# A change to a kernel

A Trainium2 kernel in Tile for eight cores. Each change is traced through the code before it is run; then its result is given, and at the end why.

## The inputs

From the reference program:

~~~python
D_MODEL = 2048
BATCH = 1
SEQ = 512
DEPTH = 1
GRID_W = 64
R_HEADS = 16
R_HEAD_DIM = 64
R_WIDTH = R_HEADS * R_HEAD_DIM
DECAY_LORA = 64
ICLR_LORA = 64
A_Q_HEADS = 16
A_KV_HEADS = 4
A_HEAD_DIM = 64
A_GROUP = A_Q_HEADS // A_KV_HEADS
A_WIDTH = A_Q_HEADS * A_HEAD_DIM
A_KV_WIDTH = A_KV_HEADS * A_HEAD_DIM
AXIS_DIM = A_HEAD_DIM // 2
Q_BLOCK = 128
ROPE_THETA = 10000.0
N_BRANCHES = 2
NORM_EPS = 1e-6
GN_EPS = 64e-5
SHIFT_SIZES = (R_WIDTH, R_WIDTH, R_WIDTH, 2 * DECAY_LORA, 2 * ICLR_LORA)
SHIFT_WIDTH = 3 * R_WIDTH + 2 * DECAY_LORA + 2 * ICLR_LORA
REST_SIZES = (R_WIDTH, A_WIDTH, A_KV_WIDTH, A_KV_WIDTH, A_WIDTH, N_BRANCHES * D_MODEL)
D_IN = SHIFT_WIDTH + 2 * R_WIDTH // 2 * 1 + 2 * A_WIDTH + 2 * A_KV_WIDTH + N_BRANCHES * D_MODEL - R_WIDTH + R_WIDTH // 1 * 0
kernel_name = "hybrid_rwkv7_axial_gqa_gated_block"
_first_inputs = setup_float32
_narrow_inputs = setup_float32
~~~

The reference program's inputs, by name, type and shape, before any split over the cores:

~~~text
x: bfloat16 [1, 512, 2048]
norm_g: bfloat16 [1, 2048]
w_in: bfloat16 [1, 2048, 11008]
shift_mu: bfloat16 [1, 2, 3328]
w0: bfloat16 [1, 2, 1024]
w_up: bfloat16 [1, 2, 64, 1024]
a0: bfloat16 [1, 2, 1024]
a_up: bfloat16 [1, 2, 64, 1024]
k_k: bfloat16 [1, 1024]
k_a: bfloat16 [1, 1024]
r_k: bfloat16 [1, 1024]
gn_w: bfloat16 [1, 1024]
gn_b: bfloat16 [1, 1024]
q_norm_g: bfloat16 [1, 64]
k_norm_g: bfloat16 [1, 64]
w_branch_rwkv: bfloat16 [1, 1024, 2048]
w_branch_attn: bfloat16 [1, 1024, 2048]
w_out: bfloat16 [1, 2048, 2048]
final_norm_g: bfloat16 [2048]
~~~

## The kernel

This version passes the check below. Parts that the changes do not touch are left out, as marked.

~~~python
from contextlib import ExitStack, nullcontext
import numpy as np
import ml_dtypes
import concourse.bass as bass
import concourse.tile as tile
from concourse import mybir
from concourse.libnrt import PhysicalAddress
from concourse.masks import make_identity
from concourse.kernels.custom_comms.operand import get_peer_info
from concourse.replica_groups import logical_to_physical_core_id
BF = mybir.dt.bfloat16
F32 = mybir.dt.float32
U16 = mybir.dt.uint16
ACT = mybir.ActivationFunctionType
ALU = mybir.AluOpType
AX = mybir.AxisListType
ALL = ("core_a", "core_b", "hbm")
GROUPS = [list(range(8))]
T, D, KT = 512, 2048, 16
NC4 = 12
KDEC = float(np.exp(-0.5))
def input_shard_spec():
# ... lines 23 to 36 left out
    }
def _constants():
    p = np.arange(128)
    ident = np.eye(128)
    blockones = (p[:, None] // 64 == p[None, :] // 64).astype(np.float64)
    center = ident - blockones / 64.0
    perm = np.zeros((128, 128))
# ... lines 44 to 47 left out
    dup = low * (p[:, None] == p[None, :] % 64)
    dperm = np.concatenate([perm[:, 0:64], perm[:, 0:64]], axis=1) * low
    ones64 = low * np.ones((128, 128))
# ... lines 51 to 54 left out
        before = (q[:, None] < f[None, :]) if d == 0 else (q[:, None] > f[None, :])
        upto = before | (q[:, None] == f[None, :])
        after = (q[:, None] > f[None, :]) if d == 0 else (q[:, None] < f[None, :])
# ... lines 58 to 68 left out
def kernel(tc, ins, outs):
    nc = tc.nc
    V, A, G, PE, SP = nc.vector, nc.scalar, nc.gpsimd, nc.tensor, nc.sync
# ... lines 72 to 78 left out
    with stack:
        sb = stack.enter_context(tc.sbuf_pool(name="sb", bufs=1))
# ... lines 81 to 83 left out
        ptp = stack.enter_context(tc.psum_pool(name="ptp", bufs=1))
        def S(shape, name, dt=BF, tag=None, bufs=None):
            if tag is None:
                return sb.tile(shape, dt, name=name)
            return sb.tile(shape, dt, name=name, tag=tag, bufs=bufs)
        def aux(shape, dt=F32):
            return axp.tile(shape, dt, name="aux", tag="aux")
        def mmt():
            return mmp.tile([128, T], F32, name="mm", tag="mm")
        def att(shape, dt=F32):
            return atp.tile(shape, dt, name="att", tag="att")
# ... lines 95 to 102 left out
        ET = mybir.EngineType
        phase1 = ExitStack()
        phase1.enter_context(tc.manual_schedule(engines={ET.SP, ET.PE, ET.Activation, ET.DVE}))
        def after(bi, other):
            tc.add_manual_dep(bi.ins, getattr(other, "ins", other).name, mybir.DependencyInfo(
                mybir.DependencyClass.Sync, mybir.DependencyReason.DATA), reason="dma order")
# ... lines 109 to 111 left out
        gate = [None]
        def loadw(name, parts, eng=SP):
            n = sum(c for _, c in parts)
            t = S([128, KT, n], name, tag="c4", bufs=NC4)
            o = 0
            for col, c in parts:
                bi = eng.dma_start(out=t[:, :, o:o + c],
                                   in_=w_in[0, :, bass.ds(col, c)].rearrange("(k p) c -> p k c", p=128))
                if gate[0] is not None:
                    after(bi, gate[0])
                o += c
            return t
        def load2(name, rows, nk=KT, eng=SP):
            ts = []
            for i in range(nk // 8):
                t = S([128, 8, 256], f"{name}{i}", tag="c4", bufs=NC4)
                bi = eng.dma_start(out=t[:], in_=rows[i * 1024:(i + 1) * 1024].rearrange("(k p) c -> p k c", p=128))
                if gate[0] is not None:
                    after(bi, gate[0])
                ts.append(t)
            return ts
# ... lines 133 to 136 left out
        A.dma_start(out=xw[64:65, :], in_=x[0, bass.ds((pid * 64 + (T - 1)) % T, 1), :])
        A.dma_start(out=xw[65:66, :], in_=x[0, bass.ds((pid * 64 + 64) % T, 1), :])
# ... lines 139 to 145 left out
        G.dma_start(out=prow2[0:2, :], in_=ins["w0"][0])
        G.dma_start(out=prow2[2:4, :], in_=ins["a0"][0])
        for i, nm in enumerate(["k_k", "k_a", "r_k", "gn_w", "gn_b"]):
            G.dma_start(out=prow2[4 + i:5 + i, :], in_=ins[nm][0:1, :])
        for j, nm in enumerate(["q_norm_g", "k_norm_g"]):
            G.dma_start(out=prow2[9 + j:10 + j, :].rearrange("o (e c) -> o e c", e=2),
                        in_=ins[nm][0:1, :].unsqueeze(1).to_broadcast([1, 2, 64]))
        G.dma_start(out=upw[:, 0, :], in_=ins["w_up"][0].rearrange("d r c -> (d r) c"))
        G.dma_start(out=upw[:, 1, :], in_=ins["a_up"][0].rearrange("d r c -> (d r) c"))
        epsx = S([128, 1], "epsx", F32)
# ... lines 156 to 187 left out
        NQ = 4
        hq = [S([128, 8, KT // NQ, 64], f"hq{i}") for i in range(NQ)]
# ... lines 190 to 192 left out
        PAT = "R p f -> S p R f"
        cc1 = phase1.enter_context(tc.collective(replica_groups=GROUPS, shared_outs=[t[:] for t in hq + [lall, oa_all] + or_all], sems=NQ + 4))
        for q in range(NQ):
            kq = KT // NQ
            cc1.remote_dma_broadcast_einops(hq[q][:].rearrange("p r k t -> p r (k t)"),
                                            hown[:, q * kq:(q + 1) * kq, :].rearrange("p k t -> p (k t)"),
                                            remote_sem=cc1.sems[q], repeat=PAT)
            cc1.wait_inc(cc1.sems[q], 16, acquire=[hq[q][:]])
        gate[0] = cc1.last_trigger
        w_r = loadw("w_r", [(pid * 128, 128)])
        def proj(ps, w, r0=0, nr=8, c0_=0, cn=128, run=1):
            for k in range(KT):
                wk = w[k // 8][:, k % 8, c0_:c0_ + cn] if isinstance(w, list) else w[:, k, c0_:c0_ + cn]
                with tc.high_priority() if k % run else nullcontext():
                    PE.matmul(ps.rearrange("p (r t) -> p r t", t=64), wk, hq[k // kq][:, r0:r0 + nr, k % kq, :],
                              start=(k == 0), stop=(k == KT - 1))
# ... lines 209 to 217 left out
        par = S([128, 21], "par", F32)
        pp = att([128, 10], BF)
        PE.transpose(pp[:], prow[:], ident0[0:10, 0:10])
        V.tensor_copy(par[:, 0:10], pp[:])
        def pc(i):
            return par[:, i:i + 1]
        c0 = S([128, 5], "c0", F32)
# ... lines 225 to 242 left out
        ident, blockones, center, perm = (cb[:, i * 128:(i + 1) * 128] for i in range(4))
        dup, dperm, ones64 = (cb[:, i * 128:(i + 1) * 128] for i in range(4, 7))
# ... lines 245 to 255 left out
        rb, kb, vb = shb
        v3 = lambda t: t[:].rearrange("p (n t) -> p n t", t=64)
        def shift(j, ps):
            A.activation(sh[j][:], ps[:], ACT.Copy, scale=c0[:, j:j + 1])
            V.scalar_tensor_tensor(sh[j][:, 1:T], ps[:, 0:T - 1], pc(j), sh[j][:, 1:T], ALU.mult, ALU.add)
            V.scalar_tensor_tensor(shb[j][:, 0:T - 1], ps[:, 1:T], pc(3 + j), sh[j][:, 0:T - 1], ALU.mult, ALU.add)
            V.tensor_copy(shb[j][:, T - 1:T], sh[j][:, T - 1:T])
        lws, thas, cums, E1, e2s, ar, bt, kt_, keff = [], [], [], [], [], [], [], [], []
# ... lines 264 to 272 left out
        qg8 = S([128, 1], "qg8", F32)
# ... lines 274 to 288 left out
        w_q = loadw("w_q", [(pid * 128 + 4352, 128)])
        kvh = pid // 2
        w_kv = loadw("w_kv", [(kvh * 64 + 5376, 64), (kvh * 64 + 5632, 64)])
        cs = S([128, 2 * T], "cs", F32, tag="PTc", bufs=1)
        after(SP.dma_start(out=cs[:], in_=cs_d[:, :]), gate[0])
        cosT, sinT = cs[:, 0:T], cs[:, T:2 * T]
# ... lines 295 to 305 left out
        inv = [S([128, T], f"inv{i}", F32, tag="f2", bufs=8) for i in range(3)]
# ... lines 307 to 353 left out
        w_zr = loadw("w_zr", [(pid * 128 + 3328, 128)])
        w_za = loadw("w_za", [(pid * 128 + 5888, 128)])
        w_ga = load2("w_ga", w_in[0, :, bass.ds(pid * 256 + 8960, 256)])
        w_gr = load2("w_gr", w_in[0, :, bass.ds(pid * 256 + 6912, 256)])
# ... lines 358 to 361 left out
        after(SP.dma_start(out=xo[:], in_=x[0, :, bass.ds(pid * 256, 256)].rearrange("(i p) c -> p i c", p=128)), gate[0])
        gf = S([128, 256], "gf")
        after(SP.dma_start(out=gf[:], in_=ins["final_norm_g"][:].unsqueeze(0).to_broadcast([128, 256])), gate[0])
        vt = S([128, 4, 128], "vt")
        RW = [S([128, 2, 2, 4, 2, 64], f"RW{d}", tag="rw4", bufs=4) for d in range(2)]
        RH = [t[:, 0] for t in RW]
        WUs = [t[:, 1] for t in RW]
        btt = [S([128, 4, 128], f"btt{d}") for d in range(2)]
        ktt = [S([128, 4, 128], f"ktt{d}") for d in range(2)]
        def tr4(srcs):
            p_ = aux([128, 4, 128], BF)
            for b in range(4):
                PE.transpose(p_[:, b, :], srcs(b), ident)
            return p_
        O_loc = S([128, 8, 64], "oloc", F32)
        Rp = [S([128, 8, 64], f"Rp{d}") for d in range(2)]
        PTm = [S([128, 8, 64], f"PTm{d}") for d in range(2)]
        Qh = [S([128, 8, 64], f"Qh{d}", F32) for d in range(2)]
        units = [(h, b, cp) for b in range(4) for cp in range(2) for h in range(2)]
        dunits = [(h, b, cp) for h in range(2) for b in range(4) for cp in range(2)]
        AM, KM, NM, XT = [], [], [], []
        for d in range(2):
            ar_d, bt_d, kt_d = ar[d], bt[d], kt_[d]
            AK = S([128, 2, 2, 4, 2, 64], f"AK{d}", tag="rw4", bufs=4)
            AM_d, KM_d = AK[:, 0], AK[:, 1]
            N_d = S([128, 2, 4, 64], f"N{d}", tag=f"P{d}", bufs=2)
            hs = lambda h: slice(64 * h, 64 * h + 64)
            pBA = [aux([128, 4, 2, 64]) for _ in range(2)]
            for h, b, cp in units:
                n = 2 * b + cp
# ... lines 392 to 395 left out
            pAB = [aux([128, 4, 64]) for _ in range(2)]
# ... lines 397 to 399 left out
            for h in range(2):
                V.tensor_tensor(N_d[:, h], pAB[h][:], maskN[d].unsqueeze(1).to_broadcast([128, 4, 64]), ALU.mult)
            pKA = [aux([128, 4, 2, 64]) for _ in range(2)]
            for h, b, cp in units:
# ... lines 404 to 410 left out
            p_ = tr4(lambda b: ar_d[:, 0, 2 * b:2 * b + 2, :].rearrange("p n t -> p (n t)"))
            A.copy(RH[d][:, :, :, 0, :].rearrange("p h b k -> p b h k"), p_[:].rearrange("p b (h k) -> p b h k", h=2))
            p_ = tr4(lambda b: bt_d[:, b * 128:(b + 1) * 128])
            A.copy(btt[d][:], p_[:])
            p_ = tr4(lambda b: kt_d[:, b * 128:(b + 1) * 128])
            A.copy(ktt[d][:], p_[:])
# ... lines 417 to 419 left out
        p_ = tr4(lambda b: vb[:, b * 128:(b + 1) * 128])
        A.copy(vt[:], p_[:])
        hs = lambda h: slice(64 * h, 64 * h + 64)
        cur = []
        for d in range(2):
# ... lines 425 to 427 left out
            cur.append((NM[d][:], AM[d][:, :, :, 0, :], X0))
        for j in range(5):
            for d in range(2):
                Pc, PTc, Xc = cur[d]
                pP = aux([128, 2, 4, 64])
                for h, b, cp in dunits:
                    PE.matmul(pP[hs(cp), h, b, :], PTc[hs(cp), h, b, :], Pc[hs(cp), h, b, :], start=True, stop=True)
                Pn = S([128, 2, 4, 64], f"P{d}_{j}", tag=f"P{d}", bufs=2)
                A.copy(Pn[:], pP[:])
                PTn = None
                if j < 4:
                    pPT = aux([128, 2, 4, 64])
                    for h, b, cp in dunits:
                        PE.matmul(pPT[hs(cp), h, b, :], Pc[hs(cp), h, b, :], PTc[hs(cp), h, b, :], start=True, stop=True)
                    PTn_t = S([128, 2, 4, 64], f"PT{d}_{j}", tag=f"PT{d}", bufs=2)
                    (A.copy if d == 0 else V.tensor_copy)(PTn_t[:], pPT[:])
                    PTn = PTn_t[:]
                pX = aux([128, 2, 4, 64])
                for h, b, cp in dunits:
                    PE.matmul(pX[hs(cp), h, b, :], Pn[hs(cp), h, b, :], Xc[hs(cp), h, b, :], start=True, stop=True)
                Xn = S([128, 2, 4, 64], f"X{d}_{j + 1}", tag=f"X{d}", bufs=2)
                V.tensor_tensor(Xn[:], pX[:], Xc[:], ALU.add)
                cur[d] = (Pn[:], PTn, Xn)
# ... lines 451 to 455 left out
        Sst = [S([128, 8, 64], f"Sst{d}") for d in range(2)]
# ... lines 457 to 467 left out
        pair = lambda t: t.rearrange("p (b c) t -> p b c t", c=2)
        Dcs = []
        for d in range(2):
            WU = WUs[d]
# ... lines 472 to 482 left out
        orders = [list(range(8)), list(range(7, -1, -1))]
        Ol_v = pair(O_loc[:])
        for d in range(2):
            WU = WUs[d]
# ... lines 487 to 502 left out
            last_s = V.tensor_copy(Sst[d][:, orders[d][1], :], Qh[d][:, orders[d][0], :])
        for i in range(1, 7):
            pS = aux([128, 2, 64])
            with tc.issue_after(last_s.ins):
                for d in range(2):
                    n = orders[d][i]
                    for h in range(2):
                        PE.matmul(pS[hs(h), d, :], PTm[d][hs(h), n, :], Sst[d][hs(h), n, :], start=True, stop=True)
            for d in range(2):
                n, nx = orders[d][i], orders[d][i + 1]
                dcol = 64 if d == 0 else 0
                last_s = V.scalar_tensor_tensor(Sst[d][:, nx, :], pS[:, d, :], E1[d][:, n, dcol:dcol + 1], Qh[d][:, n, :], ALU.mult, ALU.add)
        kes = S([128, T], "kes", tag="b1", bufs=8)
        G.tensor_tensor(kes[:], keff[0][:], keff[1][:], ALU.add)
        G.tensor_tensor(kes[:], kes[:], rb[:], ALU.mult)
        rkb = S([128, 128], "rkb")
        G.tensor_scalar(rkb[:], blockones, pc(16), None, ALU.mult)
        pcf = aux([128, T])
        PE.matmul(pcf[:], rkb[:], kes[:], start=True, stop=True)
        cvb = S([128, T], "cvb", F32)
        V.tensor_tensor(cvb[:], pcf[:], vb[:], ALU.mult)
        V.tensor_scalar(cvb[:], cvb[:], pc(18), None, ALU.add)
        ps_q = mmt()
        proj(ps_q[:], w_q, run=8)
        qg = S([128, T], "qg", tag="b1", bufs=8)
        qsq = S([128, T], "qsq", tag="b1", bufs=8)
        A.activation(qsq[:], ps_q[:], ACT.Square)
        A.activation(qg[:], ps_q[:], ACT.Copy, scale=qg8[:])
        ps_kv = mmt()
        proj(ps_kv[:], w_kv, run=8)
        kg = S([128, T], "kg", tag="b1", bufs=8)
        ksq = S([128, T], "ksq", tag="b1", bufs=8)
        va = S([128, T], "va")
        A.activation(ksq[:], ps_kv[:], ACT.Square)
        A.activation(kg[:], ps_kv[:], ACT.Copy, scale=par[:, 20:21])
        V.tensor_copy(va[:], ps_kv[:])
        for i, (lhs, sq) in ((1, (blockones, qsq)), (2, (ones64, ksq))):
            p_ = att([128, T])
            PE.matmul(p_[:], lhs, sq[:], start=True, stop=True)
            A.activation(inv[i][:], p_[:], ACT.Ln, scale=1.0 / 64, bias=epsx[:])
            A.activation(inv[i][:], inv[i][:], ACT.Exp, scale=-0.5)
        rot = []
        for i, (lhs1, lhs2, src, nm) in enumerate(((None, perm, qg, "q"), (dup, dperm, kg, "k"))):
            t1 = S([128, T], f"rt1{nm}", F32, tag="f2", bufs=8)
            t2 = S([128, T], f"rt2{nm}", F32, tag="f2", bufs=8)
            ro = S([128, T], f"ro{nm}", tag=None if nm == "q" else "b1", bufs=8)
            if lhs1 is None:
                G.tensor_tensor(t1[:], src[:], cosT, ALU.mult)
            else:
                p1 = att([128, T])
                PE.matmul(p1[:], lhs1, src[:], start=True, stop=True)
                V.tensor_tensor(t1[:], p1[:], cosT, ALU.mult)
            p2 = att([128, T])
            PE.matmul(p2[:], lhs2, src[:], start=True, stop=True)
            V.tensor_tensor(t2[:], p2[:], sinT, ALU.mult)
            G.tensor_tensor(t1[:], t1[:], t2[:], ALU.add)
            G.tensor_tensor(ro[:], t1[:], inv[1 + i][:], ALU.mult)
            rot.append(ro)
        qr, kr = rot
        kz = []
        for e in range(2):
            z_ = S([128, T], f"kz{e}")
            V.tensor_scalar(z_[:], kr[:], blockones[:, 64 * e:64 * e + 1], None, ALU.mult)
            kz.append(z_)
        vat = S([128, 4, 64], "vat")
        pv = att([128, 4, 128], BF)
        for c in range(4):
            PE.transpose(pv[:, c, :], va[:, c * 128:(c + 1) * 128], ident)
        V.tensor_copy(vat[:], pv[:, :, 64:128])
        PT = S([128, 2, 4, T], "PT", tag="PTc", bufs=1)
        def score(i):
            qt, e = i // 2, i % 2
            psc = att([128, T])
            PE.matmul(psc[:], qr[:, qt * 128:(qt + 1) * 128], kz[e][:], start=True, stop=True)
            return psc
        psc_next = score(0)
        for i in range(8):
            qt, e = i // 2, i % 2
            psc = psc_next
            nm = sb.tile([128, 1], F32, name=f"nm{i}")
            V.tensor_reduce(nm[:], psc[:], AX.X, ALU.max, negate=True)
            pe_ = S([128, T], f"pe{i}", tag="pe", bufs=3)
            sm = sb.tile([128, 1], F32, name=f"sm{i}")
            A.activation(pe_[:], psc[:], ACT.Exp, bias=nm[:], accum_out=sm[:])
            if i < 7:
                psc_next = score(i + 1)
            V.reciprocal(sm[:], sm[:])
            V.tensor_scalar(pe_[:], pe_[:], sm[:], None, ALU.mult)
            if e == 0:
                p_ = ptp.tile([128, 2, 4, 128], BF, name="pt", tag="pt")
            for c in range(4):
                PE.transpose(p_[:, e, c, :], pe_[:, c * 128:(c + 1) * 128], ident)
            (A.copy if e else V.tensor_copy)(PT[:, e, :, qt * 128:(qt + 1) * 128], p_[:, e])
        silu = []
        for nm, w in (("r", w_zr), ("a", w_za)):
            ps = mmt()
            proj(ps[:], w, run=4)
            th = S([128, T], "th" + nm, tag="b1", bufs=8)
            z = S([128, T], "z" + nm, tag="b1", bufs=8)
            s_ = S([128, T], "s" + nm)
            last_th = A.activation(th[:], ps[:], ACT.Tanh, scale=0.5)
            V.tensor_scalar(z[:], ps[:], 0.5, None, ALU.mult)
            V.scalar_tensor_tensor(s_[:], th[:], 1.0, z[:], ALU.add, ALU.mult)
            silu.append(s_)
        szr, sza = silu
        after(A.preload_act_table_set("natural_log_exp_and_others"), last_th)
# ... lines 609 to 616 left out
        po = att([128, T])
# ... lines 618 to 620 left out
        oa = S([128, T], "oa", tag="b1", bufs=8)
        V.tensor_tensor(oa[:], po[:], sza[:], ALU.mult)
# ... lines 623 to 626 left out
        xsq = S([128, T], "xsq", tag="b1", bufs=8)
        A.activation(xsq[:], pcn[:], ACT.Square)
        pvr = aux([128, T])
        pvr_mm = PE.matmul(pvr[:], blockones, xsq[:], start=True, stop=True)
        grs = S([128, T], "grs", F32, tag="f2", bufs=8)
        A.activation(grs[:], pvr[:], ACT.Ln, scale=1.0 / 64, bias=epsgn[:])
        gn_exp = A.activation(grs[:], grs[:], ACT.Exp, scale=-0.5)
        gnv = S([128, T], "gnv", F32, tag="f2", bufs=8)
        V.tensor_tensor(gnv[:], pcn[:], grs[:], ALU.mult)
        V.scalar_tensor_tensor(gnv[:], gnv[:], pc(17), cvb[:], ALU.mult, ALU.add)
        orr = S([128, T], "orr", tag="b1", bufs=8)
        V.tensor_tensor(orr[:], gnv[:], szr[:], ALU.mult)
# ... lines 639 to 641 left out
        W2 = 258
# ... lines 643 to 646 left out
        cc2 = stack.enter_context(tc.collective(replica_groups=GROUPS, shared_outs=[t[:] for t in mg_all + yall], sems=8))
        def gather2(i, dst, src):
            cc2.remote_dma_broadcast_einops(dst, src, remote_sem=cc2.sems[i], repeat=PAT)
            cc2.wait_inc(cc2.sems[i], 16, acquire=[dst])
        def to_root(i, dst, src):
            with tc.high_priority():
                for arm in tc.SwitchCoreId([mybir.EngineType.Pool], n=128):
                    rank = arm.logical % 8
                    chip = [PhysicalAddress.from_phys(logical_to_physical_core_id(arm.logical - rank + r, arm.node_id_4)) for r in range(8)]
                    peers = [get_peer_info(c, chip[0]) for c in chip]
                    me = peers[rank]
                    cc2.remote_dma(dst[:, rank, :], src, remote_sem=cc2.sems[i], pid=me.peer_pid, routing_id=me.peer_routing_id, dma_engine_mask=me.peer_dma_mask)
                    if rank == 0:
                        cc2.wait_inc(cc2.sems[i], sum(bin(p.peer_dma_mask).count("1") for p in peers), acquire=[dst])
        def gates(hf):
            out_ = []
            for nm, w in (("a", w_ga), ("r", w_gr)):
                ps = mmt()
                for m in range(2):
                    proj(ps[:, m * 256:(m + 1) * 256], w, 4 * hf, 4, c0_=m * 128, run=4)
                g_ = S([128, 2, 256], f"g{nm}{hf}")
                A.copy(g_[:], ps[:].rearrange("p (m t) -> p m t", m=2))
                with tc.issue_after(gn_exp.ins):
                    last = A.activation(g_[:], g_[:], ACT.Tanh, scale=0.5)
                V.tensor_scalar(g_[:], g_[:], 0.5, 0.5, ALU.mult, ALU.add)
                out_.append(g_)
            return out_, last
        def attn_branch(hf, ga):
            pa_ = att([128, T])
            for m in range(2):
                for k in range(8):
                    PE.matmul(pa_[:, m * 256:(m + 1) * 256], wb_a[:, k, m * 128:(m + 1) * 128], oa_all[:, k, hf * 256:(hf + 1) * 256],
                              start=(k == 0), stop=(k == 7))
            ma = S([128, 2, 256], f"ma{hf}")
            V.tensor_tensor(ma[:], pa_[:].rearrange("p (m t) -> p m t", m=2), ga[:], ALU.mult)
            return ma
        def rwkv_branch(hf, ma, gr):
            for i in range(2):
                pr_ = aux([128, 2, 128])
                for m in range(2):
                    for k in range(8):
                        PE.matmul(pr_[:, m, :], wb_r[:, k, m * 128:(m + 1) * 128],
                                  or_all[hf][:, k, i * 128:(i + 1) * 128], start=(k == 0), stop=(k == 7))
                mr = S([128, 2, 128], f"mr{hf}{i}", tag="mr", bufs=2)
                mg = S([128, 2, 128], f"mg{hf}{i}")
                t_ = slice(i * 128, (i + 1) * 128)
                V.tensor_tensor(mr[:], pr_[:], gr[:, :, t_], ALU.mult)
                V.tensor_tensor(mg[:], mr[:], ma[:, :, t_], ALU.add)
                gather2(2 * hf + i, mg_all[2 * hf + i][:], mg[:].rearrange("p m t -> p (m t)"))
        def outp(i):
            py = aux([128, 256])
            for k in range(KT):
                PE.matmul(py[:], mg_all[i][:, k // 2, (k % 2) * 128:(k % 2) * 128 + 128], w_o[k // 8][:, k % 8, :], start=(k == 0), stop=(k == KT - 1))
            y = S([128, 256], f"y{i}", F32, tag="f2", bufs=8)
            ys = S([128, 256], f"ys{i}", F32, tag="f2", bufs=8)
            msg = S([128, W2], f"msg{i}", U16)
            V.tensor_tensor(y[:], py[:], xo[:, i, :], ALU.add)
            A.activation(ys[:], y[:], ACT.Square, accum_out=msg[:, 256:258].bitcast(F32))
            V.tensor_tensor(msg[:, 0:256].bitcast(BF), y[:], gf[:], ALU.mult)
            to_root(4 + i, yall[i][:], msg[:])
        (ga0, gr0), _ = gates(0)
        (ga1, gr1), last_th = gates(1)
        after(A.preload_act_table_set("natural_log_exp_and_others"), last_th)
        mas = [attn_branch(0, ga0), attn_branch(1, ga1)]
        rwkv_branch(0, mas[0], gr0)
        rwkv_branch(1, mas[1], gr1)
        def fin(i):
            tok = slice(i * 128, (i + 1) * 128)
            st = S([128, 1], f"st{i}", F32)
            V.tensor_reduce(st[:], yall[i][:, :, 256:258].bitcast(F32), AX.XY, ALU.add)
            A.activation(st[:], st[:], ACT.Ln, scale=1.0 / D, bias=epsx[:])
            A.activation(st[:], st[:], ACT.Exp, scale=-0.5)
            fo = S([128, 8, 256], f"fo{i}", tag="c4", bufs=NC4)
            V.tensor_scalar(fo[:], yall[i][:, :, 0:256].bitcast(BF), st[:], None, ALU.mult)
            SP.dma_start(out=out[0, tok, :].rearrange("p (r c) -> p r c", r=8), in_=fo[:])
        with tc.manual_schedule(engines={ET.DVE, ET.Activation, ET.SP, ET.Pool}):
# ... lines 723 to 731 left out
~~~

## The check

Each version is built for the chip and then run in the instruction-level simulator with its race detector on. The run must end, and the outputs must be finite and agree with the reference within bounds. A version can fail by a data race, a semaphore race, a deadlock, NaN or inf, wrong values, a read of memory that it has not written, or a refusal by the build. The simulator fills memory that was never written with NaN and refuses most reads of bytes that still belong to an earlier tile. Tile gives a tile its slot at its first write; tiles of one tag take their slots in the order in which the code first writes them, while other ready work may be reordered; a deadlock over slots is found when the kernel is built. The race detector takes semaphore waits and drains, with what follows from them, as order. Queue order serves between TensorE's matmuls and transposes, except in the row-tile case below; on another engine it does not order a compute instruction's write after an earlier compute instruction's read, whatever the distance. It also counts as data races, when nothing orders them, two engines on one PSUM bank and 32-partition quadrant, reads included; two matmuls from different row tiles of one tiling mode into one bank and quadrant; and two Pool instructions in which different Q7 cores both read or both write the same 16 partitions, the cores being counted from each operand's start partition. A wait on an engine's compute instruction covers its earlier compute instructions. Most reads of SBUF or PSUM bytes last written under another tensor's name are refused, padding included.

## Change 1, to the kernel above

~~~diff
--- before.py
+++ after.py
@@ -373,19 +373,71 @@
             for b in range(4):
                 PE.transpose(p_[:, b, :], srcs(b), ident)
             return p_
+        phase2 = ExitStack()
+        phase2.enter_context(tc.manual_schedule(engines={ET.PE}))
         O_loc = S([128, 8, 64], "oloc", F32)
         Rp = [S([128, 8, 64], f"Rp{d}") for d in range(2)]
         PTm = [S([128, 8, 64], f"PTm{d}") for d in range(2)]
         Qh = [S([128, 8, 64], f"Qh{d}", F32) for d in range(2)]
         units = [(h, b, cp) for b in range(4) for cp in range(2) for h in range(2)]
         dunits = [(h, b, cp) for h in range(2) for b in range(4) for cp in range(2)]
-        AM, KM, NM, XT = [], [], [], []
-        for d in range(2):
+        hs = lambda h: slice(64 * h, 64 * h + 64)
+        va = S([128, T], "va")
+        qg = S([128, T], "qg", tag="b1", bufs=8)
+        qsq = S([128, T], "qsq", tag="b1", bufs=8)
+        kg = S([128, T], "kg", tag="b1", bufs=8)
+        ksq = S([128, T], "ksq", tag="b1", bufs=8)
+        silu, gsb, late = {}, {}, []
+        norm_exp = []
+        def proj_steps(ps, w, r0=0, nr=8, c0_=0, cn=128):
+            for k in range(KT):
+                wk = w[k // 8][:, k % 8, c0_:c0_ + cn] if isinstance(w, list) else w[:, k, c0_:c0_ + cn]
+                PE.matmul(ps.rearrange("p (r t) -> p r t", t=64), wk, hq[k // kq][:, r0:r0 + nr, k % kq, :],
+                          start=(k == 0), stop=(k == KT - 1))
+                yield nr / 8
+        def filler_steps():
+            ps = mmt()
+            yield from proj_steps(ps[:], w_kv)
+            A.activation(ksq[:], ps[:], ACT.Square)
+            A.activation(kg[:], ps[:], ACT.Copy, scale=par[:, 20:21])
+            V.tensor_copy(va[:], ps[:])
+            ps = mmt()
+            yield from proj_steps(ps[:], w_q)
+            A.activation(qsq[:], ps[:], ACT.Square)
+            A.activation(qg[:], ps[:], ACT.Copy, scale=qg8[:])
+            for nm, w in (("a", w_za), ("r", w_zr)):
+                ps = mmt()
+                yield from proj_steps(ps[:], w)
+                th = S([128, T], "th" + nm, tag="b1", bufs=8)
+                z = S([128, T], "z" + nm, tag="b1", bufs=8)
+                s_ = S([128, T], "s" + nm)
+                with tc.issue_after(norm_exp[-1].ins):
+                    last_th = A.activation(th[:], ps[:], ACT.Tanh, scale=0.5)
+                V.tensor_scalar(z[:], ps[:], 0.5, None, ALU.mult)
+                V.scalar_tensor_tensor(s_[:], th[:], 1.0, z[:], ALU.add, ALU.mult)
+                silu[nm] = s_
+            after(A.preload_act_table_set("natural_log_exp_and_others"), last_th)
+            for hf in range(2):
+                for nm, w in (("a", w_ga), ("r", w_gr)):
+                    ps = mmt()
+                    for m in range(2):
+                        yield from proj_steps(ps[:, m * 256:(m + 1) * 256], w, 4 * hf, 4, c0_=m * 128)
+                    g_ = S([128, 2, 256], f"g{nm}{hf}")
+                    A.copy(g_[:], ps[:].rearrange("p (m t) -> p m t", m=2))
+                    gsb[nm, hf] = g_
+        filler = filler_steps()
+        def fill(n):
+            while n > 1e-6:
+                c = next(filler, None)
+                if c is None:
+                    return
+                n -= c
+        AM, KM, NM = [], [], []
+        def chunk_mats(d):
             ar_d, bt_d, kt_d = ar[d], bt[d], kt_[d]
             AK = S([128, 2, 2, 4, 2, 64], f"AK{d}", tag="rw4", bufs=4)
             AM_d, KM_d = AK[:, 0], AK[:, 1]
             N_d = S([128, 2, 4, 64], f"N{d}", tag=f"P{d}", bufs=2)
-            hs = lambda h: slice(64 * h, 64 * h + 64)
             pBA = [aux([128, 4, 2, 64]) for _ in range(2)]
             for h, b, cp in units:
                 n = 2 * b + cp
@@ -393,13 +445,13 @@
             for h in range(2):
                 V.tensor_tensor(AM_d[:, h].rearrange("p b s t -> p b (s t)"), pBA[h][:].rearrange("p b s t -> p b (s t)"),
                                 maskT[d].unsqueeze(1).to_broadcast([128, 4, 128]), ALU.mult)
-            pAB = [aux([128, 4, 64]) for _ in range(2)]
+            pAB = [aux([128, 4, 64]), ptp.tile([128, 4, 64], F32, name="pt", tag="pt")]
             for h, b, cp in units:
                 n = 2 * b + cp
                 PE.matmul(pAB[h][hs(cp), b, :], ar_d[hs(h), 0, n, :], bt_d[hs(h), n * 64:n * 64 + 64], start=True, stop=True)
             for h in range(2):
                 V.tensor_tensor(N_d[:, h], pAB[h][:], maskN[d].unsqueeze(1).to_broadcast([128, 4, 64]), ALU.mult)
-            pKA = [aux([128, 4, 2, 64]) for _ in range(2)]
+            pKA = [att([128, 4, 2, 64]) for _ in range(2)]
             for h, b, cp in units:
                 n = 2 * b + cp
                 PE.matmul(pKA[h][hs(cp), b, :, :], kt_d[hs(h), n * 64:n * 64 + 64], ar_d[hs(h), :, n, :], start=True, stop=True)
@@ -408,51 +460,154 @@
                 kv_ = KM_d[:, h].rearrange("p b s t -> p b (s t)")
                 G.tensor_tensor(kv_, kv_, maskT[d].unsqueeze(1).to_broadcast([128, 4, 128]), ALU.mult)
             AM.append(AM_d); KM.append(KM_d); NM.append(N_d)
-            p_ = tr4(lambda b: ar_d[:, 0, 2 * b:2 * b + 2, :].rearrange("p n t -> p (n t)"))
-            A.copy(RH[d][:, :, :, 0, :].rearrange("p h b k -> p b h k"), p_[:].rearrange("p b (h k) -> p b h k", h=2))
-            p_ = tr4(lambda b: bt_d[:, b * 128:(b + 1) * 128])
-            A.copy(btt[d][:], p_[:])
-            p_ = tr4(lambda b: kt_d[:, b * 128:(b + 1) * 128])
-            A.copy(ktt[d][:], p_[:])
+        def token_major(d):
+            ar_d, bt_d, kt_d = ar[d], bt[d], kt_[d]
+            p1 = tr4(lambda b: ar_d[:, 0, 2 * b:2 * b + 2, :].rearrange("p n t -> p (n t)"))
+            p2 = tr4(lambda b: bt_d[:, b * 128:(b + 1) * 128])
+            p3 = tr4(lambda b: kt_d[:, b * 128:(b + 1) * 128])
+            V.tensor_copy(RH[d][:, :, :, 0, :].rearrange("p h b k -> p b h k"), p1[:].rearrange("p b (h k) -> p b h k", h=2))
+            A.copy(btt[d][:], p2[:])
+            V.tensor_copy(ktt[d][:], p3[:])
         ps_v = mmt()
         proj(ps_v[:], w_v)
         shift(2, ps_v)
+        chunk_mats(0)
+        fill(8)
+        token_major(0)
+        chunk_mats(1)
+        fill(8)
+        token_major(1)
         p_ = tr4(lambda b: vb[:, b * 128:(b + 1) * 128])
         A.copy(vt[:], p_[:])
-        hs = lambda h: slice(64 * h, 64 * h + 64)
+        fill(4)
         cur = []
         for d in range(2):
             X0 = S([128, 2, 4, 64], f"X{d}_0", tag=f"X{d}", bufs=2)
             V.tensor_tensor(X0[:].rearrange("p h b t -> p (h b) t"), AM[d][:, :, :, 0, :].rearrange("p h b t -> p (h b) t"),
                             eye.unsqueeze(1).to_broadcast([128, 8, 64]), ALU.add)
-            cur.append((NM[d][:], AM[d][:, :, :, 0, :], X0))
-        for j in range(5):
+            cur.append([NM[d][:], AM[d][:, :, :, 0, :], X0])
+        def neu_x(d, j):
+            Pn, _, Xc = cur[d]
+            pX = aux([128, 2, 4, 64])
+            for h, b, cp in dunits:
+                PE.matmul(pX[hs(cp), h, b, :], Pn[hs(cp), h, b, :], Xc[hs(cp), h, b, :], start=True, stop=True)
+            Xn = S([128, 2, 4, 64], f"X{d}_{j + 1}", tag=f"X{d}", bufs=2)
+            V.tensor_tensor(Xn[:], pX[:], Xc[:], ALU.add)
+            cur[d][2] = Xn
+        def neu_p(d, j):
+            Pc, PTc, _ = cur[d]
+            pP = aux([128, 2, 4, 64])
+            for h, b, cp in dunits:
+                PE.matmul(pP[hs(cp), h, b, :], PTc[hs(cp), h, b, :], Pc[hs(cp), h, b, :], start=True, stop=True)
+            Pn = S([128, 2, 4, 64], f"P{d}_{j}", tag=f"P{d}", bufs=2)
+            A.copy(Pn[:], pP[:])
+            PTn = None
+            if j < 4:
+                pPT = aux([128, 2, 4, 64])
+                for h, b, cp in dunits:
+                    PE.matmul(pPT[hs(cp), h, b, :], Pc[hs(cp), h, b, :], PTc[hs(cp), h, b, :], start=True, stop=True)
+                PTn_t = S([128, 2, 4, 64], f"PT{d}_{j}", tag=f"PT{d}", bufs=2)
+                (A.copy if d == 0 else V.tensor_copy)(PTn_t[:], pPT[:])
+                PTn = PTn_t[:]
+            cur[d][0], cur[d][1] = Pn[:], PTn
+        def norm(i, lhs, sq):
+            p_ = att([128, T])
+            PE.matmul(p_[:], lhs, sq[:], start=True, stop=True)
+            A.activation(inv[i][:], p_[:], ACT.Ln, scale=1.0 / 64, bias=epsx[:])
+            norm_exp.append(A.activation(inv[i][:], inv[i][:], ACT.Exp, scale=-0.5))
+        rot = {}
+        def rope(i, lhs1, lhs2, src, nm):
+            t1 = S([128, T], f"rt1{nm}", F32, tag="f2", bufs=8)
+            t2 = S([128, T], f"rt2{nm}", F32, tag="f2", bufs=8)
+            ro = S([128, T], f"ro{nm}", tag=None if nm == "q" else "b1", bufs=8)
+            if lhs1 is None:
+                G.tensor_tensor(t1[:], src[:], cosT, ALU.mult)
+            else:
+                p1 = att([128, T])
+                PE.matmul(p1[:], lhs1, src[:], start=True, stop=True)
+                V.tensor_tensor(t1[:], p1[:], cosT, ALU.mult)
+            p2 = att([128, T])
+            PE.matmul(p2[:], lhs2, src[:], start=True, stop=True)
+            V.tensor_tensor(t2[:], p2[:], sinT, ALU.mult)
+            G.tensor_tensor(t1[:], t1[:], t2[:], ALU.add)
+            G.tensor_tensor(ro[:], t1[:], inv[i][:], ALU.mult)
+            rot[nm] = ro
+        vat = S([128, 4, 64], "vat")
+        kz = []
+        def att_prep(step):
+            if step == 0:
+                norm(2, ones64, ksq)
+            elif step == 1:
+                rope(2, dup, dperm, kg, "k")
+                for e in range(2):
+                    z_ = S([128, T], f"kz{e}")
+                    V.tensor_scalar(z_[:], rot["k"][:], blockones[:, 64 * e:64 * e + 1], None, ALU.mult)
+                    kz.append(z_)
+            elif step == 2:
+                norm(1, blockones, qsq)
+            elif step == 3:
+                rope(1, None, perm, qg, "q")
+            elif step == 4:
+                pv = ptp.tile([128, 4, 128], BF, name="pt", tag="pt")
+                for c in range(4):
+                    PE.transpose(pv[:, c, :], va[:, c * 128:(c + 1) * 128], ident)
+                V.tensor_copy(vat[:], pv[:, :, 64:128])
+        PT = S([128, 2, 4, T], "PT", tag="PTc", bufs=1)
+        pes, ptt = {}, [None]
+        def score(i):
+            if i > 7:
+                return
+            qt, e = i // 2, i % 2
+            psc = att([128, T])
+            PE.matmul(psc[:], rot["q"][:, qt * 128:(qt + 1) * 128], kz[e][:], start=True, stop=True)
+            nm = sb.tile([128, 1], F32, name=f"nm{i}")
+            V.tensor_reduce(nm[:], psc[:], AX.X, ALU.max, negate=True)
+            pe_ = S([128, T], f"pe{i}", tag="pe", bufs=3)
+            sm = sb.tile([128, 1], F32, name=f"sm{i}")
+            A.activation(pe_[:], psc[:], ACT.Exp, bias=nm[:], accum_out=sm[:])
+            V.reciprocal(sm[:], sm[:])
+            V.tensor_scalar(pe_[:], pe_[:], sm[:], None, ALU.mult)
+            pes[i] = pe_
+        def trans(i):
+            qt, e = i // 2, i % 2
+            if e == 0:
+                ptt[0] = ptp.tile([128, 2, 4, 128], BF, name="pt", tag="pt")
+            p_ = ptt[0]
+            for c in range(4):
+                PE.transpose(p_[:, e, c, :], pes[i][:, c * 128:(c + 1) * 128], ident)
+            (A.copy if e else V.tensor_copy)(PT[:, e, :, qt * 128:(qt + 1) * 128], p_[:, e])
+        slots = [lambda: att_prep(0), lambda: att_prep(2), lambda: att_prep(1), lambda: att_prep(3), lambda: att_prep(4),
+                 lambda: (score(0), score(1))]
+        slots += [lambda i=i: (trans(i), score(i + 2)) for i in range(8)]
+        slots = iter(slots)
+        def slot(n):
+            a_ = next(slots, None)
+            if a_ is not None:
+                a_()
+            fill(n)
+        kes = S([128, T], "kes", tag="b1", bufs=8)
+        rkb = S([128, 128], "rkb")
+        cvb = S([128, T], "cvb", F32)
+        def bonus():
+            G.tensor_tensor(kes[:], keff[0][:], keff[1][:], ALU.add)
+            G.tensor_tensor(kes[:], kes[:], rb[:], ALU.mult)
+            G.tensor_scalar(rkb[:], blockones, pc(16), None, ALU.mult)
+        bonus()
+        for j in range(6):
             for d in range(2):
-                Pc, PTc, Xc = cur[d]
-                pP = aux([128, 2, 4, 64])
-                for h, b, cp in dunits:
-                    PE.matmul(pP[hs(cp), h, b, :], PTc[hs(cp), h, b, :], Pc[hs(cp), h, b, :], start=True, stop=True)
-                Pn = S([128, 2, 4, 64], f"P{d}_{j}", tag=f"P{d}", bufs=2)
-                A.copy(Pn[:], pP[:])
-                PTn = None
-                if j < 4:
-                    pPT = aux([128, 2, 4, 64])
-                    for h, b, cp in dunits:
-                        PE.matmul(pPT[hs(cp), h, b, :], Pc[hs(cp), h, b, :], PTc[hs(cp), h, b, :], start=True, stop=True)
-                    PTn_t = S([128, 2, 4, 64], f"PT{d}_{j}", tag=f"PT{d}", bufs=2)
-                    (A.copy if d == 0 else V.tensor_copy)(PTn_t[:], pPT[:])
-                    PTn = PTn_t[:]
-                pX = aux([128, 2, 4, 64])
-                for h, b, cp in dunits:
-                    PE.matmul(pX[hs(cp), h, b, :], Pn[hs(cp), h, b, :], Xc[hs(cp), h, b, :], start=True, stop=True)
-                Xn = S([128, 2, 4, 64], f"X{d}_{j + 1}", tag=f"X{d}", bufs=2)
-                V.tensor_tensor(Xn[:], pX[:], Xc[:], ALU.add)
-                cur[d] = (Pn[:], PTn, Xn)
+                if j > 0:
+                    neu_x(d, j - 1)
+                if j < 5:
+                    neu_p(d, j)
+                if j == 5 and d == 1:
+                    break
+                slot(3)
         for d in range(2):
             pZ = aux([128, 2, 4, 64])
             for h, b, cp in dunits:
                 PE.matmul(pZ[hs(cp), h, b, :], KM[d][hs(cp), h, b, 0, :], vt[hs(cp), b, hs(h)], start=True, stop=True)
             A.copy(RH[d][:, :, :, 1, :], pZ[:])
+        slot(4)
         Sst = [S([128, 8, 64], f"Sst{d}") for d in range(2)]
         for d in range(2):
             XTd, WU = cur[d][2], WUs[d]
@@ -465,6 +620,8 @@
                     A.copy(WU[:, h], pW[:])
                 else:
                     V.tensor_copy(WU[:, h], pW[:])
+            if d == 1:
+                slot(4)
         pair = lambda t: t.rearrange("p (b c) t -> p b c t", c=2)
         Dcs = []
         for d in range(2):
@@ -480,6 +637,9 @@
             for cp in range(2):
                 V.tensor_tensor(pair(PTm[d][:])[:, :, cp, :], eye.unsqueeze(1).to_broadcast([128, 4, 64]), pRP[cp][:, 1], ALU.subtract)
                 V.tensor_tensor(pair(Rp[d][:])[:, :, cp, :], pair(ar[d][:, 1])[:, :, cp, :], pRP[cp][:, 0], ALU.subtract)
+            if d == 0:
+                slot(4)
+        slot(4)
         orders = [list(range(8)), list(range(7, -1, -1))]
         Ol_v = pair(O_loc[:])
         for d in range(2):
@@ -500,112 +660,23 @@
                     A.copy(Ol_v[:, :, cp, :], pQO[cp][:, 1])
                 else:
                     V.tensor_tensor(Ol_v[:, :, cp, :], pQO[cp][:, 1], Ol_v[:, :, cp, :], ALU.add)
-            last_s = V.tensor_copy(Sst[d][:, orders[d][1], :], Qh[d][:, orders[d][0], :])
+            V.tensor_copy(Sst[d][:, orders[d][1], :], Qh[d][:, orders[d][0], :])
+            slot(4)
+        pcf = aux([128, T])
+        PE.matmul(pcf[:], rkb[:], kes[:], start=True, stop=True)
+        V.tensor_tensor(cvb[:], pcf[:], vb[:], ALU.mult)
+        V.tensor_scalar(cvb[:], cvb[:], pc(18), None, ALU.add)
         for i in range(1, 7):
             pS = aux([128, 2, 64])
-            with tc.issue_after(last_s.ins):
-                for d in range(2):
-                    n = orders[d][i]
-                    for h in range(2):
-                        PE.matmul(pS[hs(h), d, :], PTm[d][hs(h), n, :], Sst[d][hs(h), n, :], start=True, stop=True)
+            for d in range(2):
+                n = orders[d][i]
+                for h in range(2):
+                    PE.matmul(pS[hs(h), d, :], PTm[d][hs(h), n, :], Sst[d][hs(h), n, :], start=True, stop=True)
             for d in range(2):
                 n, nx = orders[d][i], orders[d][i + 1]
                 dcol = 64 if d == 0 else 0
-                last_s = V.scalar_tensor_tensor(Sst[d][:, nx, :], pS[:, d, :], E1[d][:, n, dcol:dcol + 1], Qh[d][:, n, :], ALU.mult, ALU.add)
-        kes = S([128, T], "kes", tag="b1", bufs=8)
-        G.tensor_tensor(kes[:], keff[0][:], keff[1][:], ALU.add)
-        G.tensor_tensor(kes[:], kes[:], rb[:], ALU.mult)
-        rkb = S([128, 128], "rkb")
-        G.tensor_scalar(rkb[:], blockones, pc(16), None, ALU.mult)
-        pcf = aux([128, T])
-        PE.matmul(pcf[:], rkb[:], kes[:], start=True, stop=True)
-        cvb = S([128, T], "cvb", F32)
-        V.tensor_tensor(cvb[:], pcf[:], vb[:], ALU.mult)
-        V.tensor_scalar(cvb[:], cvb[:], pc(18), None, ALU.add)
-        ps_q = mmt()
-        proj(ps_q[:], w_q, run=8)
-        qg = S([128, T], "qg", tag="b1", bufs=8)
-        qsq = S([128, T], "qsq", tag="b1", bufs=8)
-        A.activation(qsq[:], ps_q[:], ACT.Square)
-        A.activation(qg[:], ps_q[:], ACT.Copy, scale=qg8[:])
-        ps_kv = mmt()
-        proj(ps_kv[:], w_kv, run=8)
-        kg = S([128, T], "kg", tag="b1", bufs=8)
-        ksq = S([128, T], "ksq", tag="b1", bufs=8)
-        va = S([128, T], "va")
-        A.activation(ksq[:], ps_kv[:], ACT.Square)
-        A.activation(kg[:], ps_kv[:], ACT.Copy, scale=par[:, 20:21])
-        V.tensor_copy(va[:], ps_kv[:])
-        for i, (lhs, sq) in ((1, (blockones, qsq)), (2, (ones64, ksq))):
-            p_ = att([128, T])
-            PE.matmul(p_[:], lhs, sq[:], start=True, stop=True)
-            A.activation(inv[i][:], p_[:], ACT.Ln, scale=1.0 / 64, bias=epsx[:])
-            A.activation(inv[i][:], inv[i][:], ACT.Exp, scale=-0.5)
-        rot = []
-        for i, (lhs1, lhs2, src, nm) in enumerate(((None, perm, qg, "q"), (dup, dperm, kg, "k"))):
-            t1 = S([128, T], f"rt1{nm}", F32, tag="f2", bufs=8)
-            t2 = S([128, T], f"rt2{nm}", F32, tag="f2", bufs=8)
-            ro = S([128, T], f"ro{nm}", tag=None if nm == "q" else "b1", bufs=8)
-            if lhs1 is None:
-                G.tensor_tensor(t1[:], src[:], cosT, ALU.mult)
-            else:
-                p1 = att([128, T])
-                PE.matmul(p1[:], lhs1, src[:], start=True, stop=True)
-                V.tensor_tensor(t1[:], p1[:], cosT, ALU.mult)
-            p2 = att([128, T])
-            PE.matmul(p2[:], lhs2, src[:], start=True, stop=True)
-            V.tensor_tensor(t2[:], p2[:], sinT, ALU.mult)
-            G.tensor_tensor(t1[:], t1[:], t2[:], ALU.add)
-            G.tensor_tensor(ro[:], t1[:], inv[1 + i][:], ALU.mult)
-            rot.append(ro)
-        qr, kr = rot
-        kz = []
-        for e in range(2):
-            z_ = S([128, T], f"kz{e}")
-            V.tensor_scalar(z_[:], kr[:], blockones[:, 64 * e:64 * e + 1], None, ALU.mult)
-            kz.append(z_)
-        vat = S([128, 4, 64], "vat")
-        pv = att([128, 4, 128], BF)
-        for c in range(4):
-            PE.transpose(pv[:, c, :], va[:, c * 128:(c + 1) * 128], ident)
-        V.tensor_copy(vat[:], pv[:, :, 64:128])
-        PT = S([128, 2, 4, T], "PT", tag="PTc", bufs=1)
-        def score(i):
-            qt, e = i // 2, i % 2
-            psc = att([128, T])
-            PE.matmul(psc[:], qr[:, qt * 128:(qt + 1) * 128], kz[e][:], start=True, stop=True)
-            return psc
-        psc_next = score(0)
-        for i in range(8):
-            qt, e = i // 2, i % 2
-            psc = psc_next
-            nm = sb.tile([128, 1], F32, name=f"nm{i}")
-            V.tensor_reduce(nm[:], psc[:], AX.X, ALU.max, negate=True)
-            pe_ = S([128, T], f"pe{i}", tag="pe", bufs=3)
-            sm = sb.tile([128, 1], F32, name=f"sm{i}")
-            A.activation(pe_[:], psc[:], ACT.Exp, bias=nm[:], accum_out=sm[:])
-            if i < 7:
-                psc_next = score(i + 1)
-            V.reciprocal(sm[:], sm[:])
-            V.tensor_scalar(pe_[:], pe_[:], sm[:], None, ALU.mult)
-            if e == 0:
-                p_ = ptp.tile([128, 2, 4, 128], BF, name="pt", tag="pt")
-            for c in range(4):
-                PE.transpose(p_[:, e, c, :], pe_[:, c * 128:(c + 1) * 128], ident)
-            (A.copy if e else V.tensor_copy)(PT[:, e, :, qt * 128:(qt + 1) * 128], p_[:, e])
-        silu = []
-        for nm, w in (("r", w_zr), ("a", w_za)):
-            ps = mmt()
-            proj(ps[:], w, run=4)
-            th = S([128, T], "th" + nm, tag="b1", bufs=8)
-            z = S([128, T], "z" + nm, tag="b1", bufs=8)
-            s_ = S([128, T], "s" + nm)
-            last_th = A.activation(th[:], ps[:], ACT.Tanh, scale=0.5)
-            V.tensor_scalar(z[:], ps[:], 0.5, None, ALU.mult)
-            V.scalar_tensor_tensor(s_[:], th[:], 1.0, z[:], ALU.add, ALU.mult)
-            silu.append(s_)
-        szr, sza = silu
-        after(A.preload_act_table_set("natural_log_exp_and_others"), last_th)
+                V.scalar_tensor_tensor(Sst[d][:, nx, :], pS[:, d, :], E1[d][:, n, dcol:dcol + 1], Qh[d][:, n, :], ALU.mult, ALU.add)
+            slot(4)
         pO = aux([128, 8, 64])
         for n in range(8):
             for h in range(2):
@@ -614,20 +685,27 @@
                     PE.matmul(pO[hs(h), n, :], Sst[d][hs(h), n, :], Rp[d][hs(h), n, :], start=(i == 0), stop=(i == len(ds_) - 1))
         wkv = S([128, T], "wkv", tag="b1", bufs=8)
         V.tensor_tensor(wkv[:], pO[:].rearrange("p n t -> p (n t)"), O_loc[:].rearrange("p n t -> p (n t)"), ALU.add)
+        for a_ in slots:
+            a_()
+            fill(4)
+        fill(4)
+        while "r" not in silu:
+            fill(1)
         po = att([128, T])
         for c in range(4):
             for e in range(2):
                 PE.matmul(po[hs(e), :], vat[:, c, :], PT[:, e, c, :], start=(c == 0), stop=(c == 3))
         oa = S([128, T], "oa", tag="b1", bufs=8)
-        V.tensor_tensor(oa[:], po[:], sza[:], ALU.mult)
+        V.tensor_tensor(oa[:], po[:], silu["a"][:], ALU.mult)
         cc1.remote_dma_broadcast_einops(oa_all[:], oa[:], remote_sem=cc1.sems[NQ + 1], repeat=PAT)
         cc1.wait_inc(cc1.sems[NQ + 1], 16, acquire=[oa_all[:]])
         pcn = aux([128, T])
         PE.matmul(pcn[:], center, wkv[:], start=True, stop=True)
         xsq = S([128, T], "xsq", tag="b1", bufs=8)
         A.activation(xsq[:], pcn[:], ACT.Square)
+        fill(5)
         pvr = aux([128, T])
-        pvr_mm = PE.matmul(pvr[:], blockones, xsq[:], start=True, stop=True)
+        PE.matmul(pvr[:], blockones, xsq[:], start=True, stop=True)
         grs = S([128, T], "grs", F32, tag="f2", bufs=8)
         A.activation(grs[:], pvr[:], ACT.Ln, scale=1.0 / 64, bias=epsgn[:])
         gn_exp = A.activation(grs[:], grs[:], ACT.Exp, scale=-0.5)
@@ -635,10 +713,17 @@
         V.tensor_tensor(gnv[:], pcn[:], grs[:], ALU.mult)
         V.scalar_tensor_tensor(gnv[:], gnv[:], pc(17), cvb[:], ALU.mult, ALU.add)
         orr = S([128, T], "orr", tag="b1", bufs=8)
-        V.tensor_tensor(orr[:], gnv[:], szr[:], ALU.mult)
+        V.tensor_tensor(orr[:], gnv[:], silu["r"][:], ALU.mult)
         for i in range(2):
             cc1.remote_dma_broadcast_einops(or_all[i][:], orr[:, i * 256:(i + 1) * 256], remote_sem=cc1.sems[NQ + 2 + i], repeat=PAT)
             cc1.wait_inc(cc1.sems[NQ + 2 + i], 16, acquire=[or_all[i][:]])
+        fill(1000)
+        for key in (("a", 0), ("r", 0), ("a", 1), ("r", 1)):
+            with tc.issue_after(gn_exp.ins):
+                last_th = A.activation(gsb[key][:], gsb[key][:], ACT.Tanh, scale=0.5)
+            V.tensor_scalar(gsb[key][:], gsb[key][:], 0.5, 0.5, ALU.mult, ALU.add)
+        after(A.preload_act_table_set("natural_log_exp_and_others"), last_th)
+        phase2.close()
         W2 = 258
         mg_all = [S([128, 8, 256], f"mgall{i}", tag="c4", bufs=NC4) for i in range(4)]
         yall = [S([128, 8, W2], f"yall{i}", U16, tag="rw4", bufs=4) for i in range(4)]
@@ -658,19 +743,6 @@
                     cc2.remote_dma(dst[:, rank, :], src, remote_sem=cc2.sems[i], pid=me.peer_pid, routing_id=me.peer_routing_id, dma_engine_mask=me.peer_dma_mask)
                     if rank == 0:
                         cc2.wait_inc(cc2.sems[i], sum(bin(p.peer_dma_mask).count("1") for p in peers), acquire=[dst])
-        def gates(hf):
-            out_ = []
-            for nm, w in (("a", w_ga), ("r", w_gr)):
-                ps = mmt()
-                for m in range(2):
-                    proj(ps[:, m * 256:(m + 1) * 256], w, 4 * hf, 4, c0_=m * 128, run=4)
-                g_ = S([128, 2, 256], f"g{nm}{hf}")
-                A.copy(g_[:], ps[:].rearrange("p (m t) -> p m t", m=2))
-                with tc.issue_after(gn_exp.ins):
-                    last = A.activation(g_[:], g_[:], ACT.Tanh, scale=0.5)
-                V.tensor_scalar(g_[:], g_[:], 0.5, 0.5, ALU.mult, ALU.add)
-                out_.append(g_)
-            return out_, last
         def attn_branch(hf, ga):
             pa_ = att([128, T])
             for m in range(2):
@@ -704,12 +776,9 @@
             A.activation(ys[:], y[:], ACT.Square, accum_out=msg[:, 256:258].bitcast(F32))
             V.tensor_tensor(msg[:, 0:256].bitcast(BF), y[:], gf[:], ALU.mult)
             to_root(4 + i, yall[i][:], msg[:])
-        (ga0, gr0), _ = gates(0)
-        (ga1, gr1), last_th = gates(1)
-        after(A.preload_act_table_set("natural_log_exp_and_others"), last_th)
-        mas = [attn_branch(0, ga0), attn_branch(1, ga1)]
-        rwkv_branch(0, mas[0], gr0)
-        rwkv_branch(1, mas[1], gr1)
+        mas = [attn_branch(0, gsb["a", 0]), attn_branch(1, gsb["a", 1])]
+        rwkv_branch(0, mas[0], gsb["r", 0])
+        rwkv_branch(1, mas[1], gsb["r", 1])
         def fin(i):
             tok = slice(i * 128, (i + 1) * 128)
             st = S([128, 1], f"st{i}", F32)
~~~

### Trace

1. Hunks, in the diff's order.
- a) `phase2` opens a manual schedule on PE. `va`, `qg`, `qsq`, `kg`, `ksq` are made early (tag `b1` for four of them). A generator `filler_steps` holds the kv, q, za, zr and gate projections, and `fill(n)` draws from it.
- b) `chunk_mats(d)`: the second `pAB` moves to the `pt` bank, `pKA` moves to `att`.
- c) `token_major(d)`: three `aux` tiles are live at once, with evacuation by V, A, V. Then come calls of `chunk_mats`, `fill(8)`, `token_major` and `fill(4)`.
- d) The Neumann loop is split into `neu_x` and `neu_p`. `norm`, `rope`, `att_prep`, `score` and `trans` become functions in a list `slots`, driven by `slot(n)`. The bonus term moves up.
- e) `slot(4)` calls are spread over the later stages. The `issue_after` in the state recurrence is removed.
- f) The old projections, attention and `gates` are removed. The leftover slots are drained, and `silu` becomes a dict.
- g) The gate tanhs run after `fill(1000)`, then `phase2.close()`. The consumers read `gsb`.

2. New PSUM shapes. `ptp.tile([128, 4, 64], F32)` is 1024 bytes per partition and `att([128, 4, 2, 64])` is 2048 bytes, so each fits one 2 KiB bank. The second `pAB` is read by V and then released, before the `pv` and `trans` tiles of tag `pt`. The buffer counts of `aux`, `att` and `mm` are in left-out lines (81 to 83), so whether `token_major` can hold three `aux` tiles cannot be read off. In `chunk_mats`, two `pBA` and one `pAB` already make three in sequence, and V's evacuation of `pBA` depends on no later PE work. No finding here.

3. Counting the filler. `proj_steps(ps[:], w_kv)` has `nr=8`, so each `yield nr / 8` gives 1.0 after one matmul. The first `fill(8)` emits kv matmuls k=0..7 and the second emits k=8..15. The generator is then suspended at the yield after k=15, so the lines `A.activation(ksq[:], ps[:], ACT.Square)`, `kg` and `va` are not yet traced. Is `ksq` written before `att_prep(0)`? `fill(4)` resumes first: it traces the three evacuations, takes a new `mmt()`, and emits q matmuls k=0..3. So `ksq`, `kg` and `va` are written before the first slot. That holds for kv.

4. Does the same hold for q? The slot list is `[lambda: att_prep(0), lambda: att_prep(2), lambda: att_prep(1), lambda: att_prep(3), lambda: att_prep(4), ...`, and `slot(n)` runs `a_()` before `fill(n)`.
- j=0, d=0: `neu_p(0, 0)`, then `slot(3)`: `att_prep(0)` is `norm(2, ones64, ksq)`, which is good. Then `fill(3)` emits q k=4, 5, 6, for seven of sixteen matmuls.
- j=0, d=1: `neu_p(1, 0)`, then `slot(3)`: `att_prep(2)` is `norm(1, blockones, qsq)`. It traces `PE.matmul(p_[:], lhs, sq[:], start=True, stop=True)` with `sq = qsq`.

Who has written `qsq` by then? Its only writer is `A.activation(qsq[:], ps[:], ACT.Square)` in `filler_steps`, after `yield from proj_steps(ps[:], w_q)` is exhausted. Seven q steps have been taken and nine are left. Nothing else in the printed code fills `qsq`; its `S(...)` call only names the tile.

5. Could the later write still be ordered ahead of that read? Dependences come from the access history in trace order, so the matmul sees no earlier writer of `qsq` and gets no read-after-write edge. The later Square would instead follow the read as a write-after-read. Under `tc.manual_schedule(engines={ET.PE})` the PE order is also the written order, so the norm matmul stands before q k=7..15, on which Square depends. The tile also takes its slot only at its first write, so at the read it has no bytes of its own. The read is of a tile that was never written.

6. Following on, is it one slip only?
- j=1, d=0: `slot(3)`: `att_prep(1)` ropes k from `kg`, written. Beforehand the second slot's fill brought q to ten; after this one, thirteen.
- j=1, d=1: `att_prep(3)` is `rope(1, None, perm, qg, "q")`. It reads `qg` in `G.tensor_tensor(t1[:], src[:], cosT, ALU.mult)` and in the `perm` matmul, with only thirteen q steps taken. So `qg` is unwritten too. Its fill then reaches sixteen.
- j=2, d=0: `att_prep(4)` reads `va`, written. Its `fill(3)` finally traces `qsq` and `qg`, three slots after the first read of `qsq`.

So the order fails for both q tiles.

7. Do the remaining places fail sooner? `norm_exp[-1]` is used only at the za and zr tails, after two norms, so it is not empty. The drain loop `while "r" not in silu: fill(1)` ends because `zr` follows `za`, and so `silu["a"]` exists as well. `fill(1000)` exhausts the gates, so all four `gsb` keys exist. `rot["q"]` and `kz` are set before `score(0)`. `pcf` reads `rkb` and `kes` after `bonus()`. All of these come later in the trace than j=0, d=1.

8. Removed `with tc.issue_after(last_s.ins)`: `last_s` is on V and the block held only PE matmuls, so it gave them no queue edge. The real dependence of the `pS` matmuls on `Sst` is through tile accesses and remains. The bank pairs in `trans` (V on e=0, A on e=1, with PE writing one bank) are tracked within the one tile. No fault appears there.

9. Weighing. The read of `qsq` before its only writer is certain on every schedule, because it follows from the trace order of the generator. It is met at j=0, d=1, ahead of the same fault on `qg`. The category is a read of memory never written. If the build lets the read wait for a slot, the same line could show as a circular wait between the norm matmul and Square, which is less likely as the first report. Forecast: the version should fail on the unwritten `qsq` read.

Verdict before the run: it reads memory that it has not written, or goes out of bounds (chance of passing: 4 in 100).

### Result

The version read memory that it had not written, or went out of bounds.

~~~text
concourse.bass_interp.WorkerFailure: Worker process crashed during simulation: 1 (exit code 1), 2 (exit code 1), 3 (exit code 1), 4 (exit code 1), 5 (exit code 1), 6 (exit code 1), 7 (exit code 1), 8 (exit code 1)
Worker 1 raised RuntimeError: Attempt to read data for sbuf tensor qg_513 (id: 106) accessed memory that's potentially conflicting with
- tha1_395 (line 88, id: 58)
(The other workers' errors are in this exception's `raised`, and on stderr.)
~~~

## Trying a fix

Step 6 found this: `qg_513` is `qg`, read in the q rope before its writer is traced, as step 4 found for `qsq`. `tha1_395` is the other tensor named on its bytes. Both q readers must follow 33 filler steps; moving them keeps the order of `kes`, `ksq` and `kg`.

~~~diff
--- before.py
+++ after.py
@@ -577,6 +577,6 @@
                 PE.transpose(p_[:, e, c, :], pes[i][:, c * 128:(c + 1) * 128], ident)
             (A.copy if e else V.tensor_copy)(PT[:, e, :, qt * 128:(qt + 1) * 128], p_[:, e])
-        slots = [lambda: att_prep(0), lambda: att_prep(2), lambda: att_prep(1), lambda: att_prep(3), lambda: att_prep(4),
-                 lambda: (score(0), score(1))]
+        slots = [lambda: att_prep(0), lambda: att_prep(1), lambda: att_prep(4), lambda: None, lambda: None,
+                 lambda: att_prep(2), lambda: att_prep(3), lambda: (score(0), score(1))]
         slots += [lambda i=i: (trans(i), score(i + 2)) for i in range(8)]
         slots = iter(slots)
~~~

Before slot five the filler has taken 20 + 5·3 = 35 steps, so both q tiles are written before `norm(1, ...)` and the q rope. The 16 list entries fit the 23 `slot` calls. The `b1` tiles keep their first-write order. What remains is a slot deadlock, now that real dependences tie the q tiles to the PE order, or a fault the crash hid; both seem less likely than a pass. Chance of passing: 77 in 100.

The patched version passed the check.

The pass confirms that the q readers now follow both activations; it does not show that the slot counts are the best choice, and the patched version was not run on a chip. The patch cures the fault. It gives up filling two slots with attention work: `score(0)` and `score(1)` move from the sixth entry to the eighth. The order still rests on the `fill` counts.

## Why change 1 failed

By Tile's model a read depends only on writes traced before it, and code after a generator's last `yield` is traced only at the next pull. Before the change, `proj(ps_q[:], w_q, run=8)` and both activations stood in straight code ahead of the readers.

A chip would be likely to give wrong values too, though none was run: nothing in the code puts the writes first, so `rope` and `norm` could use stale bytes.

The trace in hindsight. Steps 3, 4 and 6 decided it by counting generator pulls; the counts 7, 10, 13 and 16 hold on recount.

Step 9's "ahead of the same fault on `qg`" holds in trace order only: the run reported `qg`, and its printed message does not name `qsq`. The read of `qg` is likely the multiply by `cosT` on Pool, which is outside the manual PE order.

Step 9's alternative, a circular wait, did not occur: a deadlock over slots is found when the kernel is built, and this version was built and reached the simulator. The buffer counts in step 2 stay unknown, but no such deadlock came of them.

The patched version keeps the same tiles and moves both q steps behind the filler's 35th pull.

To carry over. When work is moved into a generator that is pulled by counts, count the pulls before each consumer and remember that the code after the last yield runs only at the next pull; a consumer traced earlier gets no dependence on that write.
